# A change to a kernel

A Trainium2 kernel in Tile. Each change is traced through the code before it is run; then its result is given, and at the end why.

## The inputs

From the reference program:

~~~python
D_MODEL = 1024
BATCH = 1
SEQ = 2048
DEPTH = 1
HEAD_DIM = 64
MIX_WIDTH = D_MODEL
FOX_HEADS = (MIX_WIDTH // 2) // HEAD_DIM
SWA_Q_HEADS = (MIX_WIDTH // 2) // HEAD_DIM
SWA_KV_HEADS = 2
SWA_GROUP = SWA_Q_HEADS // SWA_KV_HEADS
WINDOW = 128
Q_BLOCK = 128
ROPE_THETA = 10000.0
RMS_EPS = 1e-6
FOX_W = FOX_HEADS * HEAD_DIM
SWA_W = SWA_Q_HEADS * HEAD_DIM
SWA_KV_W = SWA_KV_HEADS * HEAD_DIM
IN_SIZES = (FOX_W, FOX_W, FOX_W, FOX_HEADS, FOX_W, SWA_W, SWA_KV_W, SWA_KV_W, SWA_W)
IN_WIDTH = FOX_W * 4 + FOX_HEADS + SWA_W * 2 + SWA_KV_W * 2
N_META = 16
MIX_WIDTH_2 = D_MODEL
ATTN_WIDTH = MIX_WIDTH_2 // 2
HGRN_WIDTH = MIX_WIDTH_2 - ATTN_WIDTH
ATTN_HEADS = 8
ATTN_HEAD_DIM = ATTN_WIDTH // ATTN_HEADS
KV_RANK = 128
IDX_HEADS = 4
IDX_DIM = 64
TOPK_MAX = 256
HGRN_EXPAND = 128
HGRN_HEADS = HGRN_WIDTH // HGRN_EXPAND
HGRN_CHUNK = 64
REL_BUCKETS = 32
REL_MAX_DIST = 128
DN_ALPHA = (2 * DEPTH) ** 0.25
DN_BETA = (8 * DEPTH) ** -0.25
EPS = 1e-6
def setup_inputs(seed=0):
    out = dict(first_inputs(seed))
    for name, value in second_inputs(seed + 1).items():
        if name != "x":
            out[name + "_2"] = value
    return out
def setup_inputs(seed=0):
    import zlib
    import numpy as np
    out = dict(_drawn_inputs(seed))
    spreads = {}
    factors = {'sinks': 8.0,
     'meta_tokens_2': 6.66,
     'rel_bias_2': 8.0,
     'kv_norm_g_2': 8.0,
     'hgrn_norm_g_2': 2.851,
     'ln_b_2': 2.676}
    for name, (base, spread) in spreads.items():
        noise = np.random.default_rng([zlib.crc32(name.encode()), seed]).standard_normal(out[name].shape)
        drawn = base * np.exp(spread * noise) if base else spread * noise
        out[name] = __import__('jax').numpy.asarray(drawn.astype(out[name].dtype))
    for name, factor in factors.items():
        out[name] = (out[name] * factor).astype(out[name].dtype)
    return out
~~~

## The kernel

This version passes the check below. Parts that the changes do not touch are left out, as marked.

~~~python
import math
from contextlib import ExitStack
import numpy as np
import concourse.bass as bass
import concourse.tile as tile
from concourse import mybir
from concourse._compat import with_exitstack
F32 = mybir.dt.float32
F32R = mybir.dt.float32r
BF = mybir.dt.bfloat16
F16 = mybir.dt.float16
I32 = mybir.dt.int32
U16 = mybir.dt.uint16
AF = mybir.ActivationFunctionType
ALU = mybir.AluOpType
AX = mybir.AxisListType
PSUM = bass.MemoryType.PSUM
DRAM = bass.MemoryType.DRAM
S = 2048
D = 1024
KK = D // 128
NT = S // 128
NG = S // 512
NEG = -1.0e30
SHIFT = 8.0 * math.log(2.0)
STEPS = (2.0 ** 15, 2.0 ** 4, 2.0 ** -7)
NK = S + 16
TOPK = 256
LATE = -800
VA, ZA, QB, KB_, VB, ZB = 1024, 1544, 2056, 2568, 2696, 2824
def halves(c, heads):
    return [(c + 64 * h + 32 * a, 32) for a in range(2) for h in heads]
BLK1 = [("v", 0, [(VA, 256), (VB, 64), (1536, 8)]), ("v", 1, [(VA + 256, 256), (VB + 64, 64)]),
        ("ka", 0, [(512, 256)]), ("qa", 0, [(0, 256)]), ("ka", 1, [(768, 256)]), ("qa", 1, [(256, 256)]),
# ... lines 35 to 43 stand in the diff
OFF = 3000
MODPE = (2, 5)
CH = (5, 18)
O2 = (112, 14, 216, 22, 318)
ACAP, DCAP = 9, 12
LEVELS = (64, 32, 16, 8, 4, 2, 1)
BATCHES = [((2, 3, 4, 5, 6, 7), (8, 9, 10)), ((11, 12, 13), (14, 15))]
def ap(t, off, pat):
    return bass.AP(tensor=t.tensor, offset=t.offset + off, ap=[list(p) for p in pat])
def f32(t):
    return t.bitcast(F32)
class Ctx:
    pass
def mix(a, b):
    x = [((k + 0.5) / len(l), f) for l in (a, b) for k, f in enumerate(l)]
    return [f for _, f in sorted(x, key=lambda t: t[0])]
def weave(main, side, lo=0.0, hi=1.0):
    n, m, done = len(main), len(side), 0
    for i, f in enumerate(main):
        f()
        x = ((i + 1) / n - lo) / (hi - lo)
        while done < m and done < x * m:
            side[done]()
            done += 1
    for f in side[done:]:
        f()
def consts(K):
    nc, tc = K.nc, K.tc
    p = K.ctx.enter_context(tc.tile_pool(name="cst", bufs=1))
    jp = p.tile([128, 128], I32, name="jp")
    nc.gpsimd.iota(jp, pattern=[[1, 128]], base=0, channel_multiplier=-1)
    K.idf = p.tile([128, 128], F32, name="idf")
    nc.vector.tensor_scalar(K.idf, jp, 0.0, None, op0=ALU.is_equal)
    K.idb = p.tile([128, 128], BF, name="idb")
    nc.vector.tensor_scalar(K.idb, jp, 0.0, None, op0=ALU.is_equal)
    K.idh = p.tile([128, 128], F16, name="idh")
    nc.vector.tensor_scalar(K.idh, jp, 0.0, None, op0=ALU.is_equal)
    js = p.tile([128, 128], I32, name="js")
    nc.gpsimd.iota(js, pattern=[[1, 128]], base=-127, channel_multiplier=1)
    K.jr = p.tile([128, 128], F32R, name="jr")
    nc.vector.tensor_scalar(K.jr, js, 0.0, None, op0=ALU.is_equal)
    K.jb = p.tile([128, 128], BF, name="jb")
    nc.vector.tensor_scalar(K.jb, js, 0.0, None, op0=ALU.is_equal)
    K.mR2 = p.tile([128, 256], BF, name="mR2")
    nc.vector.tensor_scalar(K.mR2[:, :128], jp, 0.0, NEG, op0=ALU.is_le, op1=ALU.mult)
    nc.vector.tensor_scalar(K.mR2[:, 128:], jp, 0.0, NEG, op0=ALU.is_gt, op1=ALU.mult)
    K.mT2 = p.tile([128, 256], BF, name="mT2")
    nc.vector.tensor_scalar(K.mT2[:, :128], jp, 0.0, NEG, op0=ALU.is_lt, op1=ALU.mult)
    nc.vector.tensor_scalar(K.mT2[:, 128:], jp, 0.0, NEG, op0=ALU.is_ge, op1=ALU.mult)
    K.mR = K.mR2[:, 128:]
    K.mT = K.mT2[:, :128]
    K.ones = p.tile([128, 128], F32, name="ones")
    nc.vector.memset(K.ones, 1.0)
    K.mhalf = p.tile([128, 16], F32, name="mhalf")
    nc.vector.memset(K.mhalf, -0.5)
    K.sc = p.tile([128, KK], F32, name="sc")
    for n in ("hs", "hinv", "xs", "xinv", "os", "oinv", "as_", "ainv", "ows", "owinv", "cs", "cinv", "gs", "ginv"):
        setattr(K, n, p.tile([128, 1], F32, name=n))
    for n in ("fq", "fk", "fc", "fci", "sq", "sk", "sc_", "sci", "dq", "dk", "dc", "dci"):
        setattr(K, n, p.tile([128, 2], F32, name=n))
    K.hn, K.xn, K.clim = (p.tile([128, 1], F32, name=n) for n in ("hn", "xn", "clim"))
    K.shift = p.tile([128, 1], F32, name="shift")
    nc.vector.memset(K.shift, SHIFT)
    K.xss = p.tile([128, NT], F32, name="xss")
    K.bnd = p.tile([128, 8], F32, name="bnd")
    nc.vector.memset(K.bnd, 0.0)
    K.zm = p.tile([128, 64], F32, name="zm")
    K.vinv = p.tile([128, 8], F32, name="vinv")
    K.vscl = p.tile([128, 8], F32, name="vscl")
    K.vinvb = p.tile([128, 2], F32, name="vinvb")
    K.zrow = [p.tile([128, 4, 66], F16, name=f"zrow{i}") for i in range(2)]
    for z in K.zrow:
        nc.vector.memset(z, 0.0)
def rsqrt(K, out, ssq, n, eps, pool):
    nc = K.nc
# ... lines 119 to 121 left out
def pow2(K, pool, pp, am, s, inv, tag="y"):
# ... lines 123 to 136 left out
    K.nc.vector.tensor_reduce(out, x, axis=AX.X if len(x.shape) == 2 else AX.XY, op=ALU.max, apply_absolute_value=True)
# ... lines 138 to 145 left out
def norm_scale(K, pool, sq, f, s, lim=None):
# ... lines 147 to 158 left out
def load_w(K, pool, pp, src, off, n, hinv, tag="pp", dst=None, names="", raws=None):
# ... lines 160 to 181 left out
        hi = (dst or pool).tile([128, 2, n], F16, name="whi", tag="whi" + names, bufs=4 if names else K.wbufs)
        lo = (dst or pool).tile([128, 2, n], F16, name="wlo", tag="wlo" + names, bufs=4 if names else K.wbufs)
# ... lines 184 to 192 left out
def stream(K, pool, pp, blocks, tag="pp", nxt=None):
    todo = [b for b in blocks if not callable(b)]
    def load():
        return load_w(K, pool, pp, *todo.pop(0)[:4], tag=tag) if todo else None
    if nxt:
        todo.pop(0)
    nxt = nxt or load()
    for b in blocks:
        if callable(b):
            b()
        else:
            cur, nxt = nxt, load()
            b[4](*cur)
# ... lines 206 to 222 left out
def split2(K, hi, lo, src, scale=1.0):
    nc = K.nc
    nc.scalar.activation(hi, src, AF.Copy, scale=scale)
# ... lines 226 to 232 left out
    hi = sp.tile([128, 512], F16, name="ehi")[:rows, :m]
    lo = sp.tile([128, 512], F16, name="elo")[:rows, :m]
# ... lines 235 to 242 left out
def prologue(K, A, h):
    nc, tc = K.nc, K.tc
    with ExitStack() as s2:
        prw = s2.enter_context(tc.tile_pool(name="prw", bufs=1, reuse_waits="tile"))
        pre = s2.enter_context(tc.tile_pool(name="pre", bufs=2, reuse_waits="tile"))
        pa = s2.enter_context(tc.tile_pool(name="pa", bufs=1, space=PSUM, reuse_waits="tile"))
# ... lines 249 to 270 left out
        for b in range(8):
# ... lines 272 to 280 left out
            acc = wa[:, 0]
            nc.vector.tensor_scalar(acc, acc, K.sc[:, 0:1], None, op0=ALU.mult)
            for kk in range(1, KK):
                nc.vector.scalar_tensor_tensor(acc, wa[:, kk], K.sc[:, kk:kk + 1], acc, op0=ALU.mult, op1=ALU.add)
            for c in range(2):
                nc.tensor.matmul(pm[:, 2 * b + c:2 * b + c + 1], lhsT=acc[:, c * 128:(c + 1) * 128], rhs=K.ones[:, :1],
# ... lines 287 to 291 left out
        bd = pre.tile([128, 3, KK], F32, name="bd", bufs=1)
        nc.vector.scalar_tensor_tensor(bd[:, 0], G, -1.0, G, op0=ALU.mult, op1=ALU.max)
        nc.vector.scalar_tensor_tensor(bd[:, 1], mod[:, :8], -1.0, mod[:, :8], op0=ALU.mult, op1=ALU.max)
        nc.vector.tensor_tensor(bd[:, 2], bd[:, 0], bd[:, 1], op=ALU.add)
        nc.vector.scalar_tensor_tensor(bd[:, 0], bd[:, 0], 32.0, bd[:, 1], op0=ALU.mult, op1=ALU.add)
        pow2(K, pre, pa, bd[:, 0], K.hs, K.hinv, "p2")
        hb = pre.tile([128, 2], F32, name="hb", bufs=1)
        pow2(K, pre, pa, bd[:, 2], hb[:, 0:1], hb[:, 1:2], "p2")
        nc.vector.tensor_scalar(K.hn, hb[:, 0:1], 2.0 ** -7, None, op0=ALU.mult)
        nc.vector.tensor_scalar(G, G, K.hs, None, op0=ALU.mult)
        nc.vector.tensor_scalar(mod[:, :8], mod[:, :8], K.hs, None, op0=ALU.mult)
        yield
        for g in range(NG):
            if g:
                xt = normal(g)
            for kk in range(KK):
                pt = pa.tile([128, 512], F32, name="pt", bufs=4)
                for t in range(4):
                    nc.tensor.transpose(pt[:, t * 128:(t + 1) * 128], xt[t][:, kk * 128:(kk + 1) * 128], K.idf)
                hx = pre.tile([128, 512], F32, name="hx")
                nc.scalar.activation(hx, pt, AF.Identity, scale=G[:, kk:kk + 1], bias=mod[:, kk:kk + 1])
# ... lines 313 to 315 left out
def blocks1(K, A, h, sp, wp, er, ps, pso, fa, am, amb, cum):
# ... lines 317 to 323 left out
        hi = sp.tile([128, 512], F16, name="ehi")[:rows]
        lo = sp.tile([128, 512], F16, name="elo")[:rows]
        nc.scalar.copy(hi, o)
        nc.gpsimd.tensor_tensor(lo, o, hi, op=ALU.subtract)
# ... lines 328 to 330 left out
    def heads(kind, c0):
        def f(w, inv, sq):
            q, k, c, ci = (x[:, c0:c0 + 1] for x in (K.fq, K.fk, K.fc, K.fci))
            if kind == "qa":
                lim = wp.tile([128, 1], F32, name="lim", tag="lim")
                nc.vector.reciprocal(lim, k)
                norm_scale(K, wp, sq, times(K, wp, "hn8", K.hn, 8.0), q, times(K, wp, "lim2", lim, K.clim))
                score_scale(K, q, k, c, ci)
                cum_rows(K, sp, cum, c, c0)
                inv = times(K, wp, "inv8", inv, 0.125, q)
            else:
                norm_scale(K, wp, sq, K.hn, k)
                inv = times(K, wp, "inv8", inv, k)
            for c in range(2):
                for g in range(NG):
                    p = ps.tile([128, 512], F32, name="pp")
                    mm3_T(K, p, w, c * 128, h[g])
                    to = heads_q(K.d_qA, K.d_qB, c0 * 4 + c * 2, 2, g * 512, 512) if kind == "qa" else \
# ... lines 349 to 351 left out
    def rotated(kind, c0, m):
        def f(w, inv, sq):
            q, k, c, ci = (x[:, c0:c0 + 1] for x in (K.sq, K.sk, K.sc_, K.sci))
            if kind == "kb":
                angles(K, A, sp)
                norm_scale(K, wp, sq, K.hn, k)
                nc.vector.tensor_copy(K.sk[:, 1:2], k)
                inv = times(K, wp, "inv8", inv, k)
            else:
                norm_scale(K, wp, sq, times(K, wp, "hn8", K.hn, 8.0), q)
                score_scale(K, q, k, c, ci)
                inv = times(K, wp, "inv8", inv, 0.125, q)
            for g in range(NG):
                p = [ps.tile([128, 512], F32, name="pp")[:m] for _ in range(2)]
# ... lines 366 to 368 left out
                for a in range(2):
# ... lines 370 to 373 left out
                    store_rot(x, *(heads_q(K.d_qbA, K.d_qbB, c0 * 4, 4, g * 512, 512, 32 * a, 32) if kind == "qb" else
                                   heads_k(K.d_kbA, K.d_kbB, 0, 2, g * 512, 512, 32 * a, 32)))
        return f
    def values(kind, c0, n):
        def f(w, inv, sq):
            if kind == "z":
                half = times(K, wp, "half", inv, 0.5)
            for t in range(NT):
                p = ps.tile([128, 512], F32, name="pp")[:, :n]
# ... lines 383 to 385 left out
                if kind == "z":
# ... lines 387 to 390 left out
                    absmax(K, K.zm[:, 16 * c0 + t:16 * c0 + t + 1], v[:, :256])
# ... lines 392 to 401 left out
            if kind == "v" and c0 == 1:
# ... lines 403 to 411 left out
    for kind, c0, cols in BLK1:
        n = sum(m for _, m in cols)
        f = heads(kind, c0) if kind in ("qa", "ka") else rotated(kind, c0, n // 2) if kind in ("qb", "kb") else \
            values(kind, c0, n)
# ... lines 416 to 430 left out
def prod_scale(K, pool, pp, a, b, s, inv, tag):
    nc = K.nc
    t = pool.tile([128, 4], F32, name="ps4", tag="ps4", bufs=1)
    pow2(K, pool, pp, a, t[:, 0:1], t[:, 1:2], tag)
    pow2(K, pool, pp, b, t[:, 2:3], t[:, 3:4], tag)
    nc.vector.scalar_tensor_tensor(s, t[:, 0:1], 2.0 ** -15, t[:, 2:3], op0=ALU.mult, op1=ALU.mult)
    nc.vector.scalar_tensor_tensor(inv, t[:, 1:2], 2.0 ** 15, t[:, 3:4], op0=ALU.mult, op1=ALU.mult)
# ... lines 438 to 442 left out
    chi, clo = (er.tile([128, KK], F16, name=f"c{n}", bufs=1) for n in ("hi", "lo"))
    nc.vector.tensor_scalar(chi, K.sc, K.gs, None, op0=ALU.mult)
    nc.vector.scalar_tensor_tensor(clo, K.sc, K.gs, chi, op0=ALU.mult, op1=ALU.subtract)
    def block(b):
        def f(w, inv, sq):
            p = ps.tile([128, 512], F32, name="pp")[:1, :256]
# ... lines 449 to 491 left out
def scale_of(K, pool, pp, am, nh, inv, s, tag="pp"):
# ... lines 493 to 509 left out
def v_prep(K, pool, src, ld, nh, nt, dst, scl, tail=0, tags=("vraw", "vv")):
# ... lines 511 to 559 left out
    nc.vector.tensor_tensor_scan(c, K.ones, row, 0.0, op0=ALU.mult, op1=ALU.add)
# ... lines 561 to 567 left out
class Att:
    def __init__(self, K, pp, sm, pm, hi, lo):
        self.K, self.pp, self.sm, self.pm = K, pp, sm, pm
# ... lines 571 to 579 left out
    def weights(self, s, ci):
        K = self.K
        nc = K.nc
        m, n = s.shape
        p = self.pp.tile([128, 512], F32, name="p32")[:m, :n]
        hi = self.pp.tile([128, 512], F16, name="phi")[:m, :n]
        lo = self.pp.tile([128, 512], F16, name="plo")[:m, :n]
# ... lines 587 to 592 left out
        e.tensor_tensor(lo, p, hi, op=ALU.subtract)
        return hi, lo
    def max_rows(self, mx, qa):
        K = self.K
# ... lines 597 to 600 left out
        t = self.sm.tile([128, 4], F32, name="t32")
# ... lines 602 to 607 left out
        nc.scalar.copy(qa[64:66], p[64:66])
        return z
    def pv(self, o, hi, lo, v, first=False, last=False):
# ... lines 611 to 615 left out
    def norm(self, po, inv, h, dst, add=None, key="on"):
        nc = self.K.nc
        r = self.sm.tile([128, 4, 1], F32, name="r")
# ... lines 619 to 624 left out
        if h % 2 == 0:
            self.on[key] = self.sm.tile([128, 4, 128], F32, name=key, tag=key)
# ... lines 627 to 633 left out
class Swa:
    def __init__(self, K, A, op, sm, ps1, pst, pso, at):
        self.K, self.op, self.sm, self.ps1, self.pst, self.pso, self.at = K, op, sm, ps1, pst, pso, at
        self.sk = sm.tile([128, 8], F32, name="sk", bufs=1)
        nc = K.nc
        nc.sync.dma_start(self.sk, ap(A["sinks"], 0, [[0, 128], [1, 8]]))
        self.sks = sm.tile([128, 8], F32, name="sks", bufs=1)
# ... lines 641 to 644 left out
        self.ci = sm.tile([128, 2], F32, name="sci16", bufs=1)
        nc.vector.tensor_scalar(self.ci, K.sci, STEPS[1], None, op0=ALU.mult)
        self.keys = {}
    def load(self, g, kv):
        K, op = self.K, self.op
# ... lines 650 to 659 left out
    def prepare(self, g, h):
        K, op, sm = self.K, self.op, self.sm
# ... lines 662 to 670 left out
        mx = sm.tile([128, 4], F32, name="smx")
        es = sm.tile([128, 4, 1], F32, name="es")
        def score(s):
# ... lines 674 to 678 left out
            jk = sm.tile([128, 256], BF, name="jk", bufs=1)
# ... lines 680 to 688 left out
        K, at = self.K, self.at
# ... lines 690 to 721 left out
def phase_first(K, A, sk):
    nc, tc = K.nc, K.tc
    K.wbufs, K.rbufs, K.wpool = 8, 4, WPOOL[0]
    with ExitStack() as st, ExitStack() as sr:
        left = lambda s_, n: s_.enter_context(tc.tile_pool(name=n, bufs=2, reuse_waits="tile"))
        right = lambda n, b=2: sr.enter_context(tc.tile_pool(name=n, bufs=b, side="right", reuse_waits="tile"))
        hp = st.enter_context(tc.tile_pool(name="h", bufs=1, reuse_waits="tile"))
        h = [tuple(hp.tile([128, KK, 512], F16, name=f"h{n}{g}") for n in ("hi", "lo")) for g in range(NG)]
        wp, er = left(st, "w"), left(st, "er")
# ... lines 731 to 734 left out
        nxt = load_w(K, wp, ps, A["w_in"], 0, sum(n for _, n in BLK1[0][2]), K.hinv)
        next(pro, None)
        s2 = ExitStack()
        sp = left(s2, "s")
        op, pp, sm = right("fxo"), right("fxp", 3), right("fxs")
# ... lines 740 to 745 left out
        B = blocks1(K, A, h, sp, wp, er, ps, pso, fa, am, amb, cum)
        at = Att(K, pp, sm, ps1, 0.85, 0.8)
        def prepare(g, h):
# ... lines 749 to 760 left out
            mu = sm.tile([128, 4, 4], F32, name="mu")[:, :, :g + 1]
# ... lines 762 to 770 left out
            def rows():
                mx = sm.tile([128, 4], F32, name="mx")
# ... lines 773 to 808 left out
        stream(K, wp, pso, [*B[:4], lambda: units([(g, h) for g in range(NG) for h in range(4)]),
                           *(x for i in range(4) for x in (B[4 + i], gt[i])), B[8], s2.close, *B[9:]], "spo", nxt)
        prod_scale(K, er, ps, K.bnd[:, 0:2], K.zm, K.os, K.oinv, "pp")
# ... lines 812 to 814 left out
        wp = so.enter_context(tc.tile_pool(name="ow", bufs=1, reuse_waits="tile"))
        os_ = so.enter_context(tc.tile_pool(name="os", bufs=1, reuse_waits="tile"))
        sop = right("swo")
        sw = Swa(K, A, sop, sm, ps1, pst, pso, at)
        whi, wlo = load_wo(K, wp, A["w_out"], os_, ps, "pp")
        oinv = times(K, wp, "oi", K.oinv, K.owinv)
        gg = os_.tile([128, D], F32, name="gg")
        nc.sync.dma_start(gg, ap(K.d_gg, 0, [[0, 128], [1, D]]))
        E = Early(K, A, ep, os_, ps)
# ... lines 824 to 855 left out
        for g in range(NG):
            with tc.high_priority(offset=OFF):
# ... lines 858 to 865 left out
    hi = pool.tile([128, KK, D], F16, name="wohi")
    lo = pool.tile([128, KK, D], F16, name="wolo")
# ... lines 868 to 880 left out
def out_T(K, sp, pt, o, s, tag="pp", n=4, bs=range(2)):
    nc = K.nc
    hi = sp.tile([128, KK, 128], F16, name="oThi")
    lo = sp.tile([128, KK, 128], F16, name="oTlo")
    for b in bs:
        p = pt.tile([128, 512], F32, name=tag)
# ... lines 887 to 891 left out
def out_half(K, py, oT, whi, wlo, b, tag="pp", ks=range(KK)):
    nc = K.nc
    hi, lo = oT
    y = py.tile([128, 512], F32, name=tag)
# ... lines 896 to 901 left out
class Early:
    def __init__(self, K, A, pool, tmp, ps):
        nc = K.nc
        self.h = {g: tuple(pool.tile([128, KK, 512], F16, name=f"x1{n}{g}") for n in ("hi", "lo")) for g in range(NG - 1)}
# ... lines 906 to 909 left out
        bd = pool.tile([128, 4], F32, name="bd")
        nc.vector.tensor_reduce(bd[:, 0:1], K.xss, axis=AX.X, op=ALU.max)
        nc.vector.tensor_scalar(bd[:, 0:1], bd[:, 0:1], 1e-20, None, op0=ALU.max)
        nc.gpsimd.tensor_tensor(bd[:, 0:1], bd[:, 0:1], K.mhalf[:, :1], op=ALU.pow)
        nc.vector.reciprocal(bd[:, 0:1], bd[:, 0:1])
        nc.vector.tensor_reduce(bd[:, 1:2], K.bnd[:, 2:6], axis=AX.X, op=ALU.max)
        nc.vector.tensor_scalar(bd[:, 1:2], bd[:, 1:2], 32.0, None, op0=ALU.mult)
        absmax(K, bd[:, 2:3], mt.rearrange("p k n -> p (k n)"))
        pow2(K, tmp, ps, bd[:, :3], K.xs, K.xinv, "pp")
        nc.vector.tensor_scalar(K.xs, K.xs, 0.5, None, op0=ALU.mult)
        nc.vector.tensor_scalar(K.xinv, K.xinv, 2.0, None, op0=ALU.mult)
        nc.vector.tensor_scalar(K.xn, K.xs, 0.25, None, op0=ALU.mult)
        nc.vector.tensor_scalar(mhi, mt, K.xs, None, op0=ALU.mult)
        nc.vector.scalar_tensor_tensor(mlo, mt, K.xs, mhi, op0=ALU.mult, op1=ALU.subtract)
# ... lines 924 to 938 left out
        nc.vector.tensor_scalar(gkv, gkv, K.cs, None, op0=ALU.mult)
# ... lines 940 to 959 left out
        self.mhi, self.mlo, self.bd, self.lb, self.l1, self.gkv, self.up = mhi, mlo, bd, lb, l1, gkv, up
        self.wi, self.am = wi, am
    def split(self, K, ps, x, t, tag="pp"):
# ... lines 963 to 968 left out
def phase_proj2(K, A, E, finish):
    nc, tc = K.nc, K.tc
    K.wbufs, K.rbufs, K.wpool = 6, 4, WPOOL[1]
    with ExitStack() as st:
        hp = st.enter_context(tc.tile_pool(name="h2", bufs=1, side="right", reuse_waits="tile"))
        sp = st.enter_context(tc.tile_pool(name="s2", bufs=2, side="right", reuse_waits="tile"))
        ss = st.enter_context(ExitStack())
        wsel = ss.enter_context(tc.tile_pool(name="wsel", bufs=1, side="right", reuse_waits="tile"))
        s1 = ss.enter_context(tc.tile_pool(name="set1", bufs=2, side="right", reuse_waits="tile"))
        ps = st.enter_context(tc.tile_pool(name="ps2", bufs=3, space=PSUM, reuse_waits="tile"))
        pt = st.enter_context(tc.tile_pool(name="pt2", bufs=2, space=PSUM, reuse_waits="tile"))
        psc = st.enter_context(tc.tile_pool(name="psc", bufs=3, space=PSUM, reuse_waits="tile"))
        h = E.h
        h[NG - 1] = tuple(hp.tile([128, KK, 512], F16, name=f"h{n}") for n in ("hi", "lo"))
        finish(psc, "psc")
        wp = st.enter_context(tc.tile_pool(name="w2", bufs=2, reuse_waits="tile"))
        tk = st.enter_context(tc.tile_pool(name="tk", bufs=1, reuse_waits="tile"))
        mhi, mlo, bd, lb, l1, gkv, up, wi, am = E.mhi, E.mlo, E.bd, E.lb, E.l1, E.gkv, E.up, E.wi, E.am
# ... lines 987 to 989 left out
        for kind, cols in SEL2 + BLK2:
            offs[cols[0][0]] = off
            off += D * sum(n for _, n in cols)
        def meta_T(w, c0, m):
            p = ps.tile([128, 512], F32, name="pp")[:m, :16]
            mm3_T(K, p, w, c0, (mhi, mlo))
            return p
        def set1(g):
# ... lines 998 to 1000 left out
            p = ps.tile([128, 512], F32, name="pp")[:68]
            mm3_T(K, p, wkc, 0, h[g])
            evac_T(K, sp, p[:64], *([K.d_ki[i, :, g * 512:g * 512 + 512]] for i in range(2)), ik[:64])
            wr = s1.tile([4, 512], F32, name="wr", tag="sq", bufs=1)
            nc.vector.tensor_scalar(wr, p[64:68], ikc[64:68], 0.5, op0=ALU.mult, op1=ALU.mult)
            q = pt.tile([128, 512], F32, name="pt0")
# ... lines 1007 to 1011 left out
                p = ps.tile([128, 512], F32, name="pp")
# ... lines 1013 to 1015 left out
            p = ps.tile([128, 512], F32, name="pp")
            mm3_T(K, p, wkc, 68, h[g])
            latent(p, 512, g * 512, ikc)
        def latent(p, m, col, inv):
            (wk, ki), (wv, vi) = up
            sq = s1.tile([128, 512], F32, name="sq", bufs=1)[:, :m]
            nc.scalar.activation(sq, p, AF.Square, scale=inv)
            tw, tn = min(128, m), (m + 127) // 128
            pn = pt.tile([128, 512], F32, name="pt0")
# ... lines 1025 to 1027 left out
            ss = s1.tile([128, 4], F32, name="ssc")[:tw, :tn]
            nc.vector.tensor_copy(ss, pn[:tw, :tn])
            rsqrt(K, ss, ss, 128, 1e-6, s1)
            c = s1.tile([128, 512], F32, name="cT", bufs=1)[:, :m]
            nc.scalar.activation(c, p, AF.Copy, scale=times(K, s1, "gc", gkv, inv))
            pb = pt.tile([128, 512], F32, name="pt0")[:, :m]
            for t in range(tn):
                dg = s1.tile([128, 128], F32, name="dg")[:tw, :tw]
# ... lines 1036 to 1038 left out
            chi = s1.tile([128, 512], F16, name="chi", bufs=1)[:, :m]
            clo = s1.tile([128, 512], F16, name="clo", bufs=1)[:, :m]
# ... lines 1041 to 1044 left out
                pk = ps.tile([128, 512], F32, name="pp")[:, :m]
# ... lines 1046 to 1049 left out
            for t in range(tn):
                tt = slice(t * 128, t * 128 + tw)
                pv = ps.tile([128, 512], F32, name="pp")[:tw]
                nc.tensor.matmul(pv, lhsT=chi[:, tt], rhs=wv[0], start=True, stop=False)
                nc.tensor.matmul(pv, lhsT=clo[:, tt], rhs=wv[0], start=False, stop=False)
                nc.tensor.matmul(pv, lhsT=chi[:, tt], rhs=wv[1], start=False, stop=True)
                v = sp.tile([128, 512], F32, name="ev2", tag="ee")[:tw]
                nc.scalar.activation(v, pv, AF.Copy, scale=vi[:tw])
                nc.vector.tensor_reduce(am[:tw, :, col // 128 + t], v.rearrange("p (h d) -> p h d", h=8), axis=AX.X,
                                        op=ALU.max, apply_absolute_value=True)
                nc.sync.dma_start(K.d_v2[col + t * 128:col + t * 128 + tw], v)
        def set2(kind, c0):
            def f(w, inv, sq):
                if kind in ("qa", "fh", "qh"):
                    if kind == "qa":
                        q, k, c, ci = (x[:, c0 // 256:c0 // 256 + 1] for x in (K.dq, K.dk, K.dc, K.dci))
                        norm_scale(K, wp, sq, times(K, wp, "xn8", K.xn, 8.0), q)
                        score_scale(K, q, k, c, ci)
                        inv = times(K, wp, "inv8", inv, 0.125, q)
                    for cc in (0, 128):
                        if kind == "fh":
                            p = meta_T(w, cc, 128)
                            fe = sp.tile([128, 16], F32, name="fm")
                            nc.scalar.activation(fe, p, AF.Sigmoid, scale=inv)
                            forget(fe, (c0 - 1988 + cc) // 128)
                            nc.sync.dma_start(K.d_f[c0 - 1988 + cc:c0 - 1988 + cc + 128, S:], fe)
                        for g in range(NG):
                            p = ps.tile([128, 512], F32, name="pp")
                            mm3_T(K, p, w, cc, h[g])
                            gc = slice(g * 512, g * 512 + 512)
                            if kind == "qa":
                                evac_T(K, sp, p, *heads_q(K.d_q2A, K.d_q2B, (c0 + cc) // 64, 2, g * 512, 512), inv)
                                continue
                            e = sp.tile([128, 512], F32, name="ee", tag="ee")
                            nc.scalar.activation(e, p, AF.Sigmoid if kind == "fh" else AF.Silu, scale=inv)
                            d, r0 = (K.d_f, c0 + cc - 1988) if kind == "fh" else (K.d_qh, c0 + cc - 1476)
                            if kind == "fh":
                                forget(e, r0 // 128)
                            else:
                                nc.gpsimd.tensor_scalar(e, e, 128.0 ** -0.5, None, op0=ALU.mult)
                            nc.sync.dma_start(d[r0:r0 + 128, gc], e)
                    return
                if kind == "ih":
                    p = ps.tile([128, 512], F32, name="pp")[:16, :256]
                    mm3_R(K, p, w, (mhi, mlo), slice(0, 16))
                    e = sp.tile([128, 256], F32, name="er")[:16]
                    nc.scalar.activation(e, p, AF.Copy, scale=inv[:16])
                    nc.sync.dma_start(K.d_i[S:, c0 - 2500:c0 - 2500 + 256], e)
                for t in range(NT):
                    p = ps.tile([128, 512], F32, name="pp")[:, :256]
                    mm3_R(K, p, w, h[t // 4], slice((t % 4) * 128, (t % 4) * 128 + 128))
                    e = sp.tile([128, 256], F32, name="er")
                    rows = slice(t * 128, t * 128 + 128)
                    if kind == "ih":
                        nc.scalar.activation(e, p, AF.Copy, scale=inv)
                        nc.sync.dma_start(K.d_i[rows, c0 - 2500:c0 - 2500 + 256], e)
                    else:
                        z0 = c0 - 964 if kind == "ga" else 512 + c0 - 3012
                        nc.scalar.activation(e, p, AF.Silu, scale=inv)
                        absmax(K, K.zm[:, z0 // 16 + t:z0 // 16 + t + 1], e)
                        nc.sync.dma_start(K.d_z2[rows, z0:z0 + 256], e)
            return f
        for i in range(2):
            const_rows(K, K.d_k2A, 8, 64 + i, sp, STEPS[i], f"c2{i}")
        def w_of(cols):
            return A["w_in_2"], offs[cols[0][0]], sum(n for _, n in cols), K.xinv
        wsl = []
        for i, (_, cols) in enumerate(SEL2):
            raws = s1.tile([128, 4, 2, 256], F32, name="sraw", bufs=1)
            wsl.append(load_w(K, wsel, pt, *w_of(cols), tag="pt0", dst=wsel, names=f"s{i}", raws=raws))
        ik, iq = (sp.tile([128, 1], F32, name=n, bufs=1) for n in ("ik", "iq"))
        for x, (_, inv, sq) in zip((ik, iq), wsl):
            norm_scale(K, s1, sq, K.xn, x)
            nc.vector.tensor_tensor(x, x, inv, op=ALU.mult)
        index = Index(K, s1, psc, wi)
        for g in range(NG):
            set1(g)
            index.load(g)
            for i in range(max(2, 4 * g), 4 * g + 4):
                index.scores(i)
        scale_of(K, s1, pt, am, 8, K.vinv, K.vscl, "pt0")
        v_prep(K, s1, K.d_v2, 512, 8, NT, K.d_vf2, K.vscl, tail=16, tags=("sq", "cT"))
        absmax(K, bd[:, 0:1], am.rearrange("p a b -> p (a b)"))
        ss.close()
        gn = sp.tile([128, 128], F32, name="gnb", tag="er")
# ... lines 1135 to 1146 stand in the diff
        self.KI = sc.tile([128, S], F16, name="KI", bufs=1)
    def load(self, g):
        K, c = self.K, slice(g * 512, g * 512 + 512)
        for a in range(2):
            K.nc.sync.dma_start(self.KI[64 * a:64 * a + 64, c], K.d_ki[a, :, c])
    def scores(self, i):
        K, sc, KI, wi = self.K, self.sc, self.KI, self.wi
        nc = K.nc
        QI = sc.tile([128, 4, 128], F16, name="QI")
        QL = sc.tile([64, 4, 128], F16, name="QL")
        for (dst, a) in ((QI[:64], 0), (QI[64:], 0), (QL, 1)):
            nc.sync.dma_start(dst, ap(K.d_qi, a * 256 * S + i * 128, [[S, 64], [64 * S, 4], [1, 128]]))
        for u in range(i // 4 + 1):
            w = min(512, (i + 1) * 128 - u * 512)
            acc, ac2 = (sc.tile([128, 512], F32, name=n, bufs=b)[:, :w] for n, b in (("acc", 2), ("ac2", 1)))
            for h in range(4):
                p = self.psc.tile([128, 512], F32, name="psc")
                nc.tensor.matmul(p[:, :w], lhsT=QI[:, h], rhs=KI[:, u * 512:u * 512 + w], start=True, stop=False)
                nc.tensor.matmul(p[:, :w], lhsT=QL[:, h], rhs=KI[:64, u * 512:u * 512 + w], start=False, stop=True)
                t, f = (acc, ac2)[h % 2], wi[:, i, h:h + 1]
                if h < 2:
                    nc.vector.tensor_scalar(t, p[:, :w], 0.0, f, op0=ALU.max, op1=ALU.mult)
                else:
                    r = sc.tile([128, 512], F32, name="rl")[:, :w]
                    nc.scalar.activation(r, p[:, :w], AF.Relu)
                    nc.vector.scalar_tensor_tensor(t, r, f, t, op0=ALU.mult, op1=ALU.add)
            nc.gpsimd.tensor_tensor(acc, acc, ac2, op=ALU.add)
            if u == i // 4:
                nc.vector.tensor_tensor(acc[:, w - 128:], acc[:, w - 128:], K.mR, op=ALU.add)
            nc.sync.dma_start(K.d_sc[i * 128:(i + 1) * 128, u * 512:u * 512 + w], acc)
def share(tiles):
    def parts(x):
        r = []
        for i in tiles:
            a = min(max(x, i + 1 - DCAP), i + 1, ACAP)
            r.append((a, i + 1 - a))
            x -= a
        return r
    def cost(r):
        return max(sum(w * p[k] + f * (p[k] > 0) for p in r) for k, (w, f) in enumerate(COUNT))
    return min((parts(x) for x in range(sum(tiles) + len(tiles))), key=cost)
def select(K, tk, tiles, batches, late):
    nc = K.nc
    nb = len(tiles)
    flat = tk.tile([128, 128 * max(sum(i + 1 for i in b) for b in batches)], F32, name="sc")
    sc, o = [], 0
    for i in tiles:
        sc.append(flat[:, o:o + 128 * (i + 1)])
        nc.sync.dma_start(sc[-1], K.d_sc[i * 128:(i + 1) * 128, :128 * (i + 1)])
        o += 128 * (i + 1)
    st = lambda n, dt: tk.tile([128, 8], dt, name=n)[:, :nb]
    T, mm, tm, sl, nx, one = (st(n, I32) for n in ("T", "mm", "tm", "sl", "nx", "one"))
    fc, cn, lim, sg, u = (st(n, F32) for n in ("fc", "cn", "lim", "sg", "u"))
    sig, kap, th, tl = (st(n, F32) for n in ("sig", "kap", "th", "tl"))
    parts = share(tiles)
    hk, o = [], 0
    hflat = tk.tile([128, max(S, 128 * max(sum(p[1] for p in share(b)) for b in batches))], U16, name="hk")
    for n, p in enumerate(parts):
        hk.append(hflat[:, o:o + 128 * p[1]])
        o += 128 * p[1]
        if p[1]:
            nc.vector.tensor_copy(hk[n], sc[n].bitcast(U16)[:, 256 * p[0] + 1::2])
    for n, p in enumerate(parts):
        nc.vector.memset(lim[:, n:n + 1], 511.0 - 128 * p[0])
        for x, t in zip(p, (sg, cn)):
            if x == 0:
                nc.vector.memset(t[:, n:n + 1], 0.0)
    nc.vector.memset(T, -(1 << 31))
    def tofloat(dst, key):
        nc.vector.tensor_scalar(tm, key, 31, 0x7FFFFFFF, op0=ALU.arith_shift_right, op1=ALU.bitwise_and)
        nc.vector.scalar_tensor_tensor(dst.bitcast(I32), tm, -1, key, op0=ALU.bitwise_xor, op1=ALU.bitwise_xor)
    def junk(k, w):
        return tk.tile([128, S], BF, name="jk", tag=k)[:, :w]
    def count(x, t, n, op=ALU.is_ge, dst=cn):
# ... lines 1221 to 1277 left out
    with K.tc.high_priority(offset=late):
# ... lines 1279 to 1293 left out
class Hgrn:
    def __init__(self, K, A, st, py):
        nc, tc = K.nc, K.tc
        self.K, self.py = K, py
        self.cp = cp = st.enter_context(tc.tile_pool(name="hgc", bufs=1, side="right", reuse_waits="tile"))
        self.lp = st.enter_context(tc.tile_pool(name="hgl", bufs=2, side="right", reuse_waits="tile"))
        self.sp = st.enter_context(tc.tile_pool(name="hgs", bufs=1, side="right", reuse_waits="tile"))
# ... lines 1301 to 1309 left out
        K, sp, lp = self.K, self.sp, self.lp
# ... lines 1311 to 1328 left out
    def update(self, k, b, V, C, first):
        K, sp = self.K, self.sp
# ... lines 1331 to 1335 left out
        p = self.py.tile([128, 512], F32, name="y")
# ... lines 1337 to 1340 left out
        p = self.py.tile([128, 512], F32, name="y")
# ... lines 1342 to 1348 left out
            dc = sp.tile([128, 4, 1], F32, name="dc")
            nc.scalar.activation(dc, b[:, :, C - 1:C], AF.Exp)
            for h in range(4):
                nc.vector.scalar_tensor_tensor(state[:, h], state[:, h], dc[:, h], p[:, h * 128:h * 128 + 128],
                                               op0=ALU.mult, op1=ALU.add)
    def chunk(self, t):
        K, sp, lp = self.K, self.sp, self.lp
        nc = K.nc
        if t < 0:
            fT, V, k, b = self.gates(S, 16)
            self.update(k, b, V, 16, True)
            return
        rows = slice(t * 128, t * 128 + 128)
        fT, V, k, b = self.gates(t * 128, 128)
        q = lp.tile([128, 4, 128], F32, name="qT")
        nc.sync.dma_start(q, ap(K.d_qh, t * 128, [[S, 128], [128 * S, 4], [1, 128]]))
        z = lp.tile([128, 512], F32, name="zg")
        nc.sync.dma_start(z, K.d_z2[rows, 512:])
        Ts = sp.tile([128, 4, 128], F32, name="Ts")
        qk = sp.tile([128, 4, 128], F32, name="E", bufs=2)
        nc.gpsimd.tensor_tensor(qk, q, k, op=ALU.mult)
        pd = self.py.tile([128, 512], F32, name="y")
        for h in range(4):
            nc.tensor.matmul(pd[:, h:h + 1], lhsT=qk[:, h], rhs=K.ones[:, :1], start=True, stop=True)
        dd = sp.tile([128, 4], F32, name="dd")
        nc.vector.tensor_copy(dd, pd[:, :4])
        for h in range(4):
            nc.vector.tensor_scalar(Ts[:, h], K.idf, dd[:, h:h + 1], None, op0=ALU.mult)
        for li, m in enumerate(LEVELS):
            nb = 256 // m
            v4 = lambda x: x.rearrange("p h (n a m) -> p (h n) a m", a=2, m=m)
            X = sp.tile([128, 4, 128], F32, name="X", bufs=2)
            if m > 1:
                E = sp.tile([128, 4, 128], F32, name="E", bufs=2)
                bv, ev = v4(b), v4(E)
                ref = bv[:, :, 0, m - 1:m].to_broadcast([128, nb, m])
                nc.gpsimd.tensor_tensor(ev[:, :, 0], ref, bv[:, :, 0], op=ALU.subtract)
                nc.vector.tensor_tensor(ev[:, :, 1], bv[:, :, 1], ref, op=ALU.subtract)
                nc.scalar.activation(E, E, AF.Exp)
                nc.gpsimd.tensor_tensor(v4(X)[:, :, 0], v4(k)[:, :, 0], ev[:, :, 0], op=ALU.mult)
                nc.vector.tensor_tensor(v4(X)[:, :, 1], v4(q)[:, :, 1], ev[:, :, 1], op=ALU.mult)
            else:
                nc.gpsimd.tensor_copy(v4(X)[:, :, 0], v4(k)[:, :, 0])
                nc.vector.tensor_tensor(v4(X)[:, :, 1], v4(q)[:, :, 1], v4(fT)[:, :, 1], op=ALU.mult)
            p = self.py.tile([128, 4, 64], F32, name="pl", tag="y")
            for h in range(4):
                nc.tensor.matmul(p[:, h], lhsT=X[:, h], rhs=X[:, h].rearrange("p (n a m) -> p n a m", a=2, m=m)[:, :, 1],
                                 start=True, stop=True)
            if m == 64:
                nc.vector.tensor_copy(Ts[:64, :, 64:], p[:64])
            else:
                d4 = lambda x: x.rearrange("p h (n m) -> p h n m", m=m)
                nc.vector.copy_predicated(Ts.rearrange("p h (n a m) -> p h n a m", a=2, m=m)[:, :, :, 1],
                                          d4(self.mk[:, li, None, :].to_broadcast([128, 4, 64])), d4(p))
        qb = sp.tile([128, 4, 128], F32, name="X", bufs=2)
        nc.scalar.activation(qb, b, AF.Exp)
        nc.gpsimd.tensor_tensor(qb, qb, q, op=ALU.mult)
        po = self.py.tile([128, 512], F32, name="y")
        for h in range(4):
            hs = slice(h * 128, h * 128 + 128)
            nc.tensor.matmul(po[:, hs], lhsT=Ts[:, h], rhs=V[:, hs], start=True, stop=False)
            nc.tensor.matmul(po[:, hs], lhsT=qb[:, h], rhs=self.state[:, h], start=False, stop=True)
        o = sp.tile([128, 512], F32, name="o", tag="Ts")
        nc.scalar.copy(o, po)
        if t < NT - 1:
            self.update(k, b, V, 128, False)
        sq = sp.tile([128, 512], F32, name="sq", tag="E", bufs=2)
        nc.scalar.activation(sq, o, AF.Square)
        ss = sp.tile([128, 4], F32, name="ss")
        nc.vector.tensor_reduce(ss, sq.rearrange("p (h d) -> p h d", h=4), axis=AX.X, op=ALU.add)
        rs = sp.tile([128, 4], F32, name="rs")
        rsqrt(K, rs, ss, 128, 1e-6, sp)
        z3 = z.rearrange("p (h d) -> p h d", h=4)
        nc.gpsimd.tensor_tensor(z3, z3, self.gn[:, None, :].to_broadcast([128, 4, 128]), op=ALU.mult)
        for h in range(4):
# ... lines 1424 to 1444 stand in the diff
def phase_dsa(K, A, out):
    nc, tc = K.nc, K.tc
    with ExitStack() as st:
        op = st.enter_context(tc.tile_pool(name="dso", bufs=2, reuse_waits="tile"))
        pp = st.enter_context(tc.tile_pool(name="dsp", bufs=3, reuse_waits="tile"))
        sm = st.enter_context(tc.tile_pool(name="dss", bufs=2, reuse_waits="tile"))
        cp = st.enter_context(tc.tile_pool(name="dsc", bufs=1, side="right", reuse_waits="tile"))
        os_ = st.enter_context(tc.tile_pool(name="gs", bufs=1, side="right", reuse_waits="tile"))
        wp = st.enter_context(tc.tile_pool(name="gw", bufs=1, reuse_waits="tile"))
        ps1 = st.enter_context(tc.tile_pool(name="dsp1", bufs=2, space=PSUM, reuse_waits="tile"))
        pst = st.enter_context(tc.tile_pool(name="dspt", bufs=3, space=PSUM, reuse_waits="tile"))
        pso = st.enter_context(tc.tile_pool(name="dspo", bufs=1, space=PSUM, reuse_waits="tile"))
# ... lines 1457 to 1463 stand in the diff
        nc.sync.dma_start(lg, ap(A["ln_g"], 0, [[0, 128], [1, D]]))
        nc.sync.dma_start(lb, ap(A["ln_b"], 0, [[0, 128], [1, D]]))
        def masks(g):
            mk = []
            for s in range(4):
                i = 4 * g + s
                m = cp.tile([128, S if g else 512], BF, name=f"mk{s}", tag=f"mk{min(g, 1)}{s}")[:, :128 * (i + 1)]
                if i < 2:
                    if i:
                        nc.vector.memset(m[:, :128], 0.0)
                    nc.vector.tensor_copy(m[:, i * 128:], K.mR)
                else:
                    nc.sync.dma_start(m, K.d_mask[i * 128:(i + 1) * 128, :128 * (i + 1)])
                mk.append(m)
            return mk
        keys = {}
        def prepare(g, h, mk):
            n = (g + 1) * 512
            q = "q" if g else "q0"
            QA = op.tile([128, 512], F16, name="QA", tag=q + "A")
            QB = op.tile([128, 512], F16, name="QB", tag=q + "B")
            qc = slice(g * 512, g * 512 + 512)
            nc.sync.dma_start(QA[:64], K.d_q2A[h, :, qc])
            if g:
                KA = op.tile([128, NK], F16, name="KA")
                KB = op.tile([128, NK], F16, name="KB")
                v = op.tile([128, NT + 1, 129], F16, name="v")
                nc.sync.dma_start(KA[:66, :n + 16], K.d_k2A[h, :, :n + 16])
                nc.sync.dma_start(KB[:, :n + 16], K.d_k2B[h, :, :n + 16])
                nc.sync.dma_start(QB, K.d_q2B[h, :, qc])
                nc.sync.dma_start(v[:, :4 * g + 5], K.d_vf2[h][:, :4 * g + 5])
                bT = op.tile([128, 2, 384], F32R, name="bT")
                bTb = op.tile([128, 256], BF, name="bTb")
                nc.sync.dma_start(f32(bT), ap(K.d_rb, h * 512, [[1, 128], [8 * 512, 2], [1, 384]]))
                nc.gpsimd.tensor_copy(bTb, f32(bT)[:, 0, :256])
                keys[h] = KA, KB, v, bT, bTb
                bM = None
            else:
                KA, KB, v, bT, bTb = keys[h]
                nc.sync.dma_start(QB, K.d_q2B[h, :, qc])
                bM = op.tile([16, 2, 256], F32R, name="bM")
                bMb = op.tile([16, 128], BF, name="bMb")
                nc.sync.dma_start(f32(bM), ap(K.d_rb, h * 512 + 128, [[1, 16], [8 * 512, 2], [1, 256]]))
                nc.gpsimd.tensor_copy(bMb, f32(bM)[:, 0, :128])
            mu = sm.tile([128, 4, 5], F32, name="mu", tag="mu" if g else "mu0")[:, :, :g + 2]
            def score(s, u):
                i = 4 * g + s
                w = (s + 1) * 128 if u == g else 512
                p = ps1.tile([128, 512], F32, name="p1")
                near = [(j, 0 if j == i else 128) for j in (i - 1, i) if j >= 0 and j // 4 == u]
                nc.tensor.matmul(p[:, :w], lhsT=QA[:64, s * 128:s * 128 + 128], rhs=KA[:64, 16 + u * 512:16 + u * 512 + w],
                                 start=True, stop=not near)
                for x, (j, b) in enumerate(near):
                    nc.tensor.matmul(p[:, (j % 4) * 128:(j % 4) * 128 + 128], lhsT=bTb[:, b:b + 128], rhs=jb,
                                     start=False, stop=x == len(near) - 1)
                jk = sm.tile([128, 512], BF, name="jk", bufs=1)
                nc.vector.tensor_tensor_reduce(jk[:, :w], p[:, :w], mk[s][:, u * 512:u * 512 + w], 1.0, 3.0 * NEG,
                                               op0=ALU.add, op1=ALU.max, accum_out=mu[:, s, u:u + 1])
            def meta():
                p = ps1.tile([128, 512], F32, name="p1")
                for s in range(4):
                    nc.tensor.matmul(p[:, s * 16:s * 16 + 16], lhsT=QA[:64, s * 128:s * 128 + 128],
                                     rhs=KA[:64, :16], start=s == 0, stop=False, skip_group_check=True)
                if g == 0:
                    nc.tensor.matmul(p[:, :16], lhsT=bMb, rhs=jb[:16, 112:], start=False, stop=True,
                                     skip_group_check=True)
                nc.vector.tensor_reduce(mu[:, :, g + 1:g + 2], p[:, :64].rearrange("p (t m) -> p t m", t=4), axis=AX.X,
                                        op=ALU.max)
            def rows():
                mx = sm.tile([128, 4], F32, name="mx")
                nc.vector.tensor_reduce(mx, mu, axis=AX.X, op=ALU.max)
                at.max_rows(mx, QA)
            steps = [meta] + [lambda s=s, u=u: score(s, u) for s in range(4) for u in range(g + 1)] + [rows]
            return (KA, KB, QA, QB, v, bT, bM), steps
        def main(g, h, ops, mk):
# ... lines 1539 to 1576 left out
        def out2(t, n):
# ... lines 1578 to 1589 left out
            oT = out_T(K, os_, py, a, K.as_, "y", n)
            for b in range(2):
                y = out_half(K, py, oT, whi, wlo, b, "y", [*range(n), *range(4, KK)])
# ... lines 1593 to 1595 left out
        def out2_last(t, x1, on):
# ... lines 1597 to 1600 left out
            oT = out_T(K, os_, py, z, K.as_, "y", 1, [0])
            for b in range(2):
                y = out_half(K, py, oT, whi[:, 3:4], wlo[:, 3:4], b, "y", [0])
                c = slice(b * 512, b * 512 + 512)
                nc.vector.tensor_tensor(x1[:, c], x1[:, c], y, op=ALU.add)
        def norm2(t, x1):
# ... lines 1607 to 1614 left out
            nc.vector.tensor_scalar(r1, r1, ainv, None, op0=ALU.mult)
# ... lines 1616 to 1628 left out
        for gh in steps[:2]:
            x, side = prepare(*gh, mks[gh[0]])
# ... lines 1631 to 1634 left out
        for i, (g, h) in enumerate(steps):
# ... lines 1636 to 1643 left out
            if i == 0:
                with tc.high_priority(offset=-3000):
                    whi, wlo = load_wo(K, wp, A["w_out_2"], os_, py, "y")
                    ainv = times(K, wp, "ai", K.ainv, K.owinv)
                    ainv2 = times(K, wp, "ai2", ainv, ainv)
                    afac = wp.tile([128, 1], F32, name="afac")
                    nc.vector.reciprocal(afac, ainv)
                    nc.vector.tensor_scalar(afac, afac, 2.0 ** 0.25, None, op0=ALU.mult)
            done += 4 * g + 5
            while fill and fill[0][0] <= done:
                _, p, f = fill.pop(0)
                with tc.high_priority(offset=p):
# ... lines 1656 to 1662 left out
        K = Ctx()
        K.nc, K.tc, K.ctx = nc, tc, ctx
# ... lines 1665 to 1680 left out
def layout(i):
    f = lambda a: np.ascontiguousarray(a)
    w_in = f(i["w_in"][0])
    def blocks(w, cols):
        return f(np.concatenate([np.concatenate([w[:, c:c + n] for c, n in b], axis=1).reshape(KK, 128, -1)
                                 .transpose(1, 0, 2).reshape(-1) for b in cols]))
    A = {}
# ... lines 1688 to 1690 left out
    A["w_ada"] = blocks(i["w_ada"][0], [[(256 * b, 256)] for b in range(12)])
# ... lines 1692 to 1695 left out
    A["w_in"] = blocks(w_in, [c for _, _, c in BLK1])
# ... lines 1697 to 1700 left out
    A["w_in_2"] = blocks(w2, [c for _, c in SEL2 + BLK2])
# ... lines 1702 to 1727 left out
def kernel(**inputs):
    import concourse.bacc as bacc
    from concourse.bass_utils import run_bass_kernel_spmd
    A = layout({k: np.asarray(v) for k, v in inputs.items()})
    nc = bacc.Bacc("TRN2", target_bir_lowering=False, num_devices=1)
    aps = {k: nc.dram_tensor(f"in_{k}_dram", v.shape, mybir.dt.from_np(v.dtype), kind="ExternalInput").ap()
           for k, v in A.items()}
    out = nc.dram_tensor("out_0_dram", (S, D), F32, kind="ExternalOutput").ap()
# ... lines 1736 to 1739 left out
~~~

## The check

Each version is built for the chip and then run in the instruction-level simulator with its race detector on. The run must end, and the outputs must be finite and agree with the reference within bounds. A version can fail by a data race, a semaphore race, a deadlock, NaN or inf, wrong values, a read of memory that it has not written, or a refusal by the build. The simulator fills memory that was never written with NaN and refuses most reads of bytes that still belong to an earlier tile. Tile gives a tile its slot at its first write; tiles of one tag take their slots in the order in which the code first writes them, while other ready work may be reordered; a deadlock over slots is found when the kernel is built.

## Change 1, to the kernel above

~~~diff
--- before.py
+++ after.py
@@ -35,9 +35,9 @@
         ("kb", 0, halves(KB_, range(2))), ("qb", 0, halves(QB, range(4))), ("qb", 1, halves(QB, range(4, 8))),
         ("z", 0, [(ZA, 256)]), ("z", 1, [(ZA + 256, 256)]), ("z", 2, [(ZB, 256)]), ("z", 3, [(ZB + 256, 256)])]
 SEL2 = [("kc", [(896, 68), (512, 128)]), ("qi", [(640, 256)])]
-BLK2 = [("fh", [(1988, 256)]), ("ih", [(2500, 256)]), ("qh", [(1476, 256)]), ("gh", [(3012, 256)]),
-        ("fh", [(2244, 256)]), ("ih", [(2756, 256)]), ("qh", [(1732, 256)]), ("gh", [(3268, 256)]),
-        ("qa", [(0, 256)]), ("qa", [(256, 256)]), ("ga", [(964, 256)]), ("ga", [(1220, 256)])]
+BLK2 = [("fh", [(1988, 256)]), ("fh", [(2244, 256)]), ("gh", [(3012, 256)]), ("gh", [(3268, 256)]),
+        ("ga", [(964, 256)]), ("ga", [(1220, 256)]), ("qh", [(1476, 256)]), ("qh", [(1732, 256)]),
+        ("qa", [(0, 256)]), ("qa", [(256, 256)]), ("ih", [(2500, 256)]), ("ih", [(2756, 256)])]
 PST = 2
 COUNT = ((106, 250), (95, 60))
 WPOOL = (True, True)
@@ -1135,12 +1135,14 @@
         nc.sync.dma_start(gn, ap(A["hgrn_norm_g"], 0, [[0, 128], [1, 128]]))
         absmax(K, bd[:, 1:2], gn)
         nc.vector.tensor_scalar(bd[:, 1:2], bd[:, 1:2], 11.5, None, op0=ALU.mult)
-        stream(K, wp, pt, [(*w_of(cols), set2(kind, cols[0][0])) for kind, cols in BLK2], "pt0")
+        blocks = [(*w_of(cols), set2(kind, cols[0][0])) for kind, cols in BLK2]
+        stream(K, wp, pt, [*blocks[:10], lambda: rel_rows(K, A, sp, pt, "pt0"), *blocks[10:]], "pt0")
         tk2 = st.enter_context(tc.tile_pool(name="tk2", bufs=1, side="right", reuse_waits="tile"))
         for x, y in BATCHES:
             select(K, tk, x, [b[0] for b in BATCHES], LATE * (x[0] > 8))
             select(K, tk2, y, [b[1] for b in BATCHES], LATE * (y[0] > 8))
-        prod_scale(K, sp, pt, bd[:, :2], K.zm, K.as_, K.ainv, "pt0")
+        with tc.high_priority(offset=-300):
+            prod_scale(K, sp, pt, bd[:, :2], K.zm, K.as_, K.ainv, "pt0")
 class Index:
     def __init__(self, K, sc, psc, wi):
         self.K, self.sc, self.psc, self.wi = K, sc, psc, wi
@@ -1424,21 +1426,21 @@
             hs = slice(h * 128, h * 128 + 128)
             nc.vector.scalar_tensor_tensor(o[:, hs], o[:, hs], rs[:, h:h + 1], z[:, hs], op0=ALU.mult, op1=ALU.mult)
         nc.sync.dma_start(K.d_a[rows, 512:], o)
-def rel_rows(K, A, sp, tp, pp):
+def rel_rows(K, A, sp, pp, tag):
     nc = K.nc
     rb = sp.tile([32, 8], F32, name="rb", bufs=1)
     r31 = sp.tile([32, 8], F32, name="r31", bufs=1)
-    oh = tp.tile([32, 512], F32, name="oh", tag="p32")
+    oh = sp.tile([32, 512], F32, name="oh", tag="ee")
     nc.sync.dma_start(rb, A["rel_bias"])
     nc.sync.dma_start(r31, ap(A["rel_bias"], 31 * 8, [[0, 32], [1, 8]]))
     nc.sync.dma_start(oh, A["buckets"])
     nc.vector.tensor_tensor(rb, rb, r31, op=ALU.subtract)
     for g in range(2):
         nc.vector.tensor_scalar(rb[:, 4 * g:4 * g + 4], rb[:, 4 * g:4 * g + 4], K.dc[:32, g:g + 1], None, op0=ALU.mult)
-    p = pp.tile([128, 512], F32, name="y")
+    p = pp.tile([128, 512], F32, name=tag)
     nc.tensor.matmul(p[:8], lhsT=rb, rhs=oh, start=True, stop=True)
-    hi = tp.tile([8, 512], F32R, name="rhi", tag="p32")
-    lo = tp.tile([8, 512], F32R, name="rlo", tag="p32")
+    hi = sp.tile([8, 512], F32R, name="rhi", tag="ee")
+    lo = sp.tile([8, 512], F32R, name="rlo", tag="ee")
     split2(K, hi, lo, p[:8])
     nc.sync.dma_start(K.d_rb[0], f32(hi))
     nc.sync.dma_start(K.d_rb[1], f32(lo))
@@ -1457,7 +1459,6 @@
         py = st.enter_context(tc.tile_pool(name="dspy", bufs=2, space=PSUM, reuse_waits="tile"))
         at = Att(K, pp, sm, ps1, 0.85, 0.6)
         hg = Hgrn(K, A, st, py)
-        rel_rows(K, A, sm, pp, py)
         jr, jb = K.jr, K.jb
         lg = os_.tile([128, D], F32, name="lg")
         lb = wp.tile([128, D], F32, name="lbb")
~~~

### Trace

1. The hunks in order.
 - `BLK2` is permuted: fh, fh, gh, gh, ga, ga, qh, qh, qa, qa, ih, ih. It touches `offs`, the packed `w_in_2`, and the order of tiles under `pp`, `ee`, `er` and `pt0`.
 - `stream` gets a callable after ten blocks, which calls `rel_rows(K, A, sp, pt, "pt0")`. It touches pool `s2` (new tags `rb`, `r31`; existing tag `ee`), PSUM pool `pt2` and DRAM `K.d_rb`.
 - `prod_scale` is wrapped in `tc.high_priority(offset=-300)`. It touches `ps4` in `sp`, `pt0` banks, `K.as_` and `K.ainv`.
 - `rel_rows` changes signature; `oh`, `rhi` and `rlo` move from tag `p32` to tag `ee`.
 - `phase_dsa` loses its `rel_rows` call, and with it `rb`/`r31` in `dss`, three `p32` tiles and one `y` tile.

2. Does the permutation read wrong weights? The device offsets come from `for kind, cols in SEL2 + BLK2: offs[cols[0][0]] = off`, advancing by `D * sum(n)`. The host packs with `blocks(w2, [c for _, c in SEL2 + BLK2])`. Both walk the same list. The first columns 1988, 2244, 3012, 3268, 964, 1220, 1476, 1732, 0, 256, 2500, 2756 are distinct, and differ from the `SEL2` keys 896 and 640. First trip: fh 1988 starts at D*(196+256) = 1024*452. Second: plus 1024*256. Last: 1024*(452+11*256). Host and device agree. Closed.

3. Do the outputs depend on the old order? Each block addresses by `c0`. For fh, `r0 = c0 + cc - 1988` gives 0, 128, 256, 384. For ih, columns `c0 - 2500` are 0 and 256. For gh, `z0` is 512 or 768, so `zm` columns start at 32 and 48; for ga, `z0` is 0 or 256, starting at 0 and 16. With t from 0 to 15 all 64 columns are rewritten exactly once. The body of `forget` is left out; its printed arguments are a tile and an index from `c0`, with values 0 to 3, as before the permutation. Nothing printed carries order. Closed.

4. Does `stream` treat the callable correctly? `todo` filters out callables, so it holds 12 blocks. `nxt` is None, so `load()` fetches block 0. Trip 0: cur = block 0, nxt = block 1. Trip 9 (second qa): cur = 9, nxt = block 10, then `b[4](*cur)`. Trip 10 is callable: `b()` runs with block 10 already loaded and still in `nxt`. Trip 11: cur = 10, nxt = 11. Last trip: cur = 11, `load()` returns None. The pairing of weights with functions holds. Prefetch depth remains one, so the weight slots see the same live range in block counts, plus the short `rel_rows`.

5. Is `K.dc` written before `rel_rows` reads `K.dc[:32, g:g + 1]` for g = 0, 1? The qa blocks are list items 8 and 9, with `c0 // 256` equal to 0 and 1; each calls `score_scale(K, q, k, c, ci)` with `c` a column of `K.dc`. Both precede the callable at position 10. The body of `score_scale` is not printed; its role as writer follows from the names, and in the old version `rel_rows` also read `dc` with these same two calls as the available producers. Both columns are therefore produced earlier in program order, and Tile orders the read. The slice `blocks[:10]` is exactly large enough. Closed.

6. Do three `ee` tiles in a pool of two slots deadlock? `oh`, `rhi` and `rlo` share two slots. Earlier `ee` tiles come from fh and qh; each `e` ends with its `dma_start` and is then released. `oh` takes one slot by DMA. `rhi` takes the other when `split2` runs its activation from `p[:8]`. `rlo` needs `oh`'s slot. The last reader of `oh` is `nc.tensor.matmul(p[:8], lhsT=rb, rhs=oh, ...)`, and that matmul needs only `rb` and a `pt0` bank. It precedes both halves of `split2`, so `oh` is free before `rlo` must be written. `rhi` stays live for the residual, which itself writes `rlo` in the slot that `oh` frees, and for its store. No cycle. The later ih blocks use `er`, not `ee`.

7. Is the bank supply sound? `pt0` has two banks. `load_w` for block 10 precedes, `p` of `rel_rows` comes next, and `load_w` for block 11 follows. `p` waits on `rb`, which waits on `K.dc`, which waits on the scales of blocks 8 and 9, loaded earlier. `p` is released by the two reads in `split2`. If block 11's load waits for that bank, nothing in `rel_rows` needs block 11. The product is 512 fp32 columns, 2048 bytes, one bank, which is the limit the Trainium skill's PSUM page states.

8. Are the operands legal? `rb` and `oh` start at partition 0 with 32 partitions; `rhi` and `rlo` are 8 by 512 of 4-byte elements, the size of an `ee` slot. `split2` reads one PSUM tensor, `p[:8]`, and writes SBUF; its lines after the activation are left out, and their operand kinds are unchanged. `A["rel_bias"]` and `A["buckets"]` are names in the dictionary that carries `w_in_2`; the `kernel` code forms one `A` by `layout`. The new tags add two tiles of 32 bytes per partition times one buffer, so growth is small and the total cannot be formed.

9. Is `K.d_rb` written before its reads? Its allocation is left out. The writes `nc.sync.dma_start(K.d_rb[0], f32(hi))` and `[1]` now occur in `phase_proj2`; readers are `ap(K.d_rb, h * 512, ...)` and `ap(K.d_rb, h * 512 + 128, ...)` in `prepare`, which still follow in program order. Is there an older writer or a second user printed between? None appears. The dependency stays between a DMA and a DMA, tracked by Tile; the DMA page of the Trainium skill says a semaphore is required between them, and Tile generates it.

10. Can the delayed `prod_scale` harm anything? A priority offset changes choice among ready instructions, not the recorded dependencies. Its readers are `out_T(..., K.as_, ...)` and `times(K, wp, "ai", K.ainv, K.owinv)` in `phase_dsa`, both later in program order, so they wait. Is there a slot cycle? PSUM in `phase_proj2` is 3+2+3 = 8 banks, and `phase_dsa` opens 2+3+1+2 = 8, so two later tiles overlay the `pt2` banks and must wait for `prod_scale`. Its inputs `bd[:, :2]` and `K.zm` are produced by `absmax`, and for `bd[:, 1:2]` a `tensor_scalar` after it, before `prod_scale`, none of them in `phase_dsa`. The wait runs one way only: the new phase on the old. A deferred instruction is still ready, so it is issued when the others block.

11. Does removing the call in `phase_dsa` leave a gap? Tag `p32` is still used in `Att.weights` and tag `y` in `Hgrn` and `out_T`; each tile there has its own writer. `rb` and `r31` have no other reader in that phase. No manual waits belonged to the block.

12. Weighing. No printed line gives a fault. The riskiest new access is `rlo` taking the `ee` slot of `oh`; it is closed by the matmul, the last reader of `oh`, preceding `split2`. Next is the read of `K.dc`, closed by `blocks[:10]` holding both qa blocks. Left over are the unseen allocation of `K.d_rb` and the scheduler's handling of the deferred `prod_scale` across the phase boundary. The forecast is a pass.

Verdict before the run: it passes the check (chance of passing: 86 in 100).

### Result

The version passed the check.

## Why change 1 passed

A near version read memory that it had not written, or went out of bounds:

~~~text
RuntimeError: Attempt to read data for sbuf tensor dc_107 (id: 42) accessed memory that's uninitialized
~~~

From that version to this one (the hunks that bear on the fault; 3 others are left out):

~~~diff
--- before.py
+++ after.py
@@ -1131,5 +1131,4 @@
         v_prep(K, s1, K.d_v2, 512, 8, NT, K.d_vf2, K.vscl, tail=16, tags=("sq", "cT"))
         absmax(K, bd[:, 0:1], am.rearrange("p a b -> p (a b)"))
-        rel_rows(K, A, s1, pt, "pt0")
         ss.close()
         gn = sp.tile([128, 128], F32, name="gnb", tag="er")
@@ -1137,5 +1136,6 @@
         absmax(K, bd[:, 1:2], gn)
         nc.vector.tensor_scalar(bd[:, 1:2], bd[:, 1:2], 11.5, None, op0=ALU.mult)
-        stream(K, wp, pt, [(*w_of(cols), set2(kind, cols[0][0])) for kind, cols in BLK2], "pt0")
+        blocks = [(*w_of(cols), set2(kind, cols[0][0])) for kind, cols in BLK2]
+        stream(K, wp, pt, [*blocks[:10], lambda: rel_rows(K, A, sp, pt, "pt0"), *blocks[10:]], "pt0")
         tk2 = st.enter_context(tc.tile_pool(name="tk2", bufs=1, side="right", reuse_waits="tile"))
         for x, y in BATCHES:
~~~

The place that could most easily have broken is the read of `K.dc[:32, g:g + 1]` for g = 0 and 1 inside `rel_rows`. The printed calls that hand out columns of `K.dc` are in `set2`: for `kind == "qa"`, `score_scale(K, q, k, c, ci)` receives column `c0 // 256`, which is 0 or 1. The body of `score_scale` is not printed.

The line that keeps the order right is `[*blocks[:10], lambda: rel_rows(K, A, sp, pt, "pt0"), *blocks[10:]]`. The two qa blocks are items 8 and 9, so both columns are written before the callable at position 10.

The near version called `rel_rows(K, A, s1, pt, "pt0")` before `ss.close()` and before any of `BLK2`. Its message, uninitialized `dc_107`, names the tile but not the instruction; the reader is likely that `tensor_scalar`. `Hgrn` has a tile also named `dc`, but its `AF.Exp` writes it just before use. In the starting kernel `rel_rows` ran in `phase_dsa`, after the whole stream.

The rule comes from the code and message: Tile orders a read only behind writes already traced, so a read traced first gets no wait for the later write; in the near version it found memory that was uninitialized. The new `BLK2` order is not what saves it: the old order also had qa at 8 and 9.

On a chip. No chip run of this version is shown, and a pass in the simulator leaves that open.

The trace in hindsight. Step 5 decided it: it named the read of `K.dc`, its two qa calls and `blocks[:10]` being "exactly large enough". Step 12 ranked the `ee` slot of `oh` above it, whereas the near run failed on `dc`.

Step 6 is incomplete: "Earlier `ee` tiles come from fh and qh" omits `ev2` in `latent`, which also has tag `ee` in `sp`. That tile too ends with a store, so its conclusion stands.

Steps 5, 8 and 9 rested on the left-out `score_scale`, the rest of `split2` and the allocation of `K.d_rb`. Step 10's bank overlay and its "issued when the others block" were guesses about the allocator and scheduler. The pass settles these doubts for the simulator only.

To carry over. When a helper is moved earlier in a traced kernel, find the call that writes each shared tile it reads, column by column, and check that all of those calls are traced before the new call site.
